# A change to a kernel

A Trainium2 kernel in raw Bass. Each change is traced through the code before it is run; then its result is given, and at the end why.

## The inputs

From the reference program:

~~~python
D_MODEL = 1024
BATCH = 1
SEQ = 512
DEPTH = 2
N_MIXERS = 2
SB_HEADS = 16
SB_HEAD_DIM = D_MODEL // SB_HEADS
SB_BLOCK = 128
RET_HEADS = 4
RET_QK_DIM = D_MODEL // RET_HEADS
RET_V_DIM = 2 * D_MODEL // RET_HEADS
RET_CHUNK = 128
ROPE_BASE = 10000.0
MLP_HIDDEN = 4 * D_MODEL
RMS_EPS = 1e-6
GN_EPS = 1e-6
N_SB_LAYERS = (DEPTH + N_MIXERS - 1) // N_MIXERS
N_RET_LAYERS = DEPTH // N_MIXERS
F32 = jnp.float32
DEPTH_2 = 1
CHUNK = 64
EPS = 1e-6
ATT_HEADS = 8
ATT_KV_HEADS = 2
ATT_HEAD_DIM = 64
IDX_HEADS = 8
IDX_HEAD_DIM = 64
TOPK_MAX = 256
Q_BLOCK = 128
MLSTM_HEADS = 4
MLSTM_QK_DIM = 64
MLSTM_V_DIM = 128
CONV_WIDTH = 4
MIX_A = ATT_HEADS * ATT_HEAD_DIM
MIX_B = MLSTM_HEADS * MLSTM_V_DIM
D_FF = 2816
D_IN = sum(SPLIT_WIDTHS)
_drawn_inputs = setup_inputs
def setup_inputs(seed=0):
    out = dict(first_inputs(seed))
    for name, value in second_inputs(seed + 1).items():
        if name != "x":
            out[name + "_2"] = value
    return out
def setup_inputs(seed=0):
    import zlib
    import numpy as np
    out = dict(_drawn_inputs(seed))
    spreads = {}
    factors = {'ffn1_norm_2': 5.055,
     'mix_norm_2': 3.714,
     'q_norm_2': 27.159,
     'k_norm_2': 27.619,
     'idx_k_norm_2': 26.335,
     'conv_b_2': 5.229,
     'b_i_2': 200.0,
     'b_f_2': 39.256,
     'm_head_norm_2': 47.407,
     'ffn2_norm_2': 21.759}
    for name, (base, spread) in spreads.items():
        noise = np.random.default_rng([zlib.crc32(name.encode()), seed]).standard_normal(out[name].shape)
        drawn = base * np.exp(spread * noise) if base else spread * noise
        out[name] = __import__('jax').numpy.asarray(drawn.astype(out[name].dtype))
    for name, factor in factors.items():
        out[name] = (out[name] * factor).astype(out[name].dtype)
    return out
~~~

## The kernel

This version passes the check below. Parts that the changes do not touch are left out, as marked.

~~~python
from contextlib import ExitStack
import numpy as np
import concourse.bass as bass
from concourse import mybir
F32 = mybir.dt.float32
F32R = mybir.dt.float32r
ALU = mybir.AluOpType
ACT = mybir.ActivationFunctionType
AX_X = mybir.AxisListType.X
SBUF_BYTES = 224 * 1024 - 32
ARENA_BYTES = 124032
P = 128
T = 512
TB = T // P
D = 1024
DC = D // P
KC = 8
# ... lines 18 to 46 left out
RUN_AT, N_BLOCKS = {}, 0
for _name, _count in (("sb", 3 * DC), ("sb_out", DC), ("mlp0", 2 * DC * len(MLP_GROUPS)),
# ... lines 49 to 53 left out
    RUN_AT[_name] = N_BLOCKS
    N_BLOCKS += _count
# ... lines 56 to 60 left out
ATT_FROM, ATT_UNITS = slot_of("GATE"), 4 * TB
# ... lines 62 to 106 left out
def pairs(eng, first, blocks, body, step=2, peel=False):
    turns = blocks // step
    assert turns * step == blocks and step % 2 == 0
    if turns == 1 or peel:
        body((first, None), None)
    if turns == 1:
        return
    with eng.Fori(int(peel), turns) as t:
        body((first, t * (step // 2)), t)
# ... lines 116 to 119 left out
def build(nc, stream, params, tables, tables_ret, tables_mix, x_in, out):
    with ExitStack() as ctx:
        where = [(nc.sbuf_base + 63) // 64 * 64]
        def sb(name, shape, dt=F32, over=None):
            size = int(np.prod(shape[1:])) * 4
            spot = where[0] if over is None else over
            t = nc.alloc_sbuf_tensor_at(name, shape, dt, offset=spot)
            if over is None:
                where[0] += (size + 31) // 32 * 32
            return t
        def sem(name):
            return ctx.enter_context(nc.semaphore(name))
        x_hi = sb("x_hi", [P, DC, T], F32R)
        x_lo = sb("x_lo", [P, DC, T], F32R)
        w_hi = sb("w_hi", [P, 2, KC, P], F32R)
        w_lo = sb("w_lo", [P, 2, KC, P], F32R)
        arena = where[0]
        top = arena + ARENA_BYTES
        where[0] = top
        h = sb("h", [P, DC, T])
        raw = sb("raw", [P, 2, KC, P])
        prm = sb("prm", [P, n_param + ML_QK])
        tab = sb("tab", [P, 4, P])
        ident, neg_tri, strict, head_mean = (tab[:, i] for i in range(4))
        ones = sb("ones", [P, 4, P])
        mean_d, mean_v, one, neg_one = (ones[:, i] for i in range(4))
        eps_mean_d = neg_one
        eps = sb("eps", [P, 2])
        g_both = sb("g_both", [P, 2 * DC])
        std = sb("std", [P, T])
        rstd = sb("rstd", [P, T], over=top - T * 4)
        u_sum = rstd
# ... lines 152 to 157 stand in the diff
            return prm[0:rows, c:c + 1]
        where[0] = arena
        u_hi = sb("u_hi", [P, 2, KC, T], F32R)
        u_lo = sb("u_lo", [P, 2, KC, T], F32R)
        u_act = sb("u_act", [P, T])
        u = sb("u", [P, 2, T])
        sq_new = sb("sq_new", [P, T])
        std_final = sb("std_final", [P, T])
        inv_final = sb("inv_final", [P, T])
        where[0] = arena
        x_tok = sb("x_tok", [P, TB, D])
        where[0] = arena
        o_hi = sb("o_hi", [P, DC, T], F32R)
        o_lo = sb("o_lo", [P, DC, T], F32R)
        sb_q = sb("sb_q", [P, T])
        sb_k = sb("sb_k", [P, T])
        sb_v = sb("sb_v", [P, T])
        sb_vt = sb("sb_vt", [P, 2, TB, P])
        q_hi = sb("q_hi", [P, 2, T], F32R)
        q_lo = sb("q_lo", [P, 2, T], F32R)
        k_hi = sb("k_hi", [P, 2, 2, T], F32R)
        k_lo = sb("k_lo", [P, 2, 2, T], F32R)
        z_ex = sb("z_ex", [P, 2, Z_COLS])
        z_sp = sb("z_sp", [P, 2, Z_COLS])
        sp_hi = sb("sp_hi", [P, 2, Z_COLS], F32R)
        sp_lo = sb("sp_lo", [P, 2, Z_COLS], F32R)
        tab_r = sb("tab_r", [P, 3, P], F32R)
        neg_one_r = sb("neg_one_r", [P, P], F32R)
        ident_r, neg_tri_r, strict_r = (tab_r[:, i] for i in range(3))
        where[0] = arena
        y_hi = sb("y_hi", [P, 2 * DC, T], F32R)
        y_lo = sb("y_lo", [P, 2 * DC, T], F32R)
# ... lines 190 to 194 left out
        r_v = sb("r_v", [P, TB, RET_V])
# ... lines 196 to 198 left out
        r_sum, r_rstd = xn[:, 0], xn[:, 1]
        v_mean = sb("v_mean", [P, 2, TB])
# ... lines 201 to 206 left out
        m_v = sb("m_v", [P, ML_HEADS, TB, ML_V + 1])
# ... lines 208 to 224 left out
        a_v = sb("a_v", [P, TB, P])
# ... lines 226 to 230 left out
        tab_mix = sb("tab_mix", [P, 6, P])
        later_keys, mean_h = tab_mix[:, 4], tab_mix[:, 5]
        ident_m = sb("ident_m", [P, P], F32R)
        iw = sb("iw", [P, TB, IDX_HEADS])
        stat = sb("stat", [P, 6, 2 * ATT_UNITS])
        m_a = sb("m_a", [P, 2, TB, ML_HEADS])
        m_st = sb("m_st", [P, 9, 2, 2])
        g_kq = sb("g_kq", [P, 1])
        assert where[0] <= top - T * 4
        yb_hi = sb("yb_hi", [P, 4, T], F32R, over=arena)
        yb_lo = sb("yb_lo", [P, 4, T], F32R, over=arena + 4 * T * 4)
        gates = sb("gates", [P, 2 * DC, T], over=arena + 8 * T * 4)
        ya_hi = sb("ya_hi", [P, 4, T], F32R, over=mg_at - 8 * T * 4)
        ya_lo = sb("ya_lo", [P, 4, T], F32R, over=mg_at - 4 * T * 4)
        g_hi = sb("g_hi", [P, T], F32R, over=mg_at - 5 * T * 4)
        g_lo = sb("g_lo", [P, T], F32R, over=mg_at - 4 * T * 4)
        mg_hi = sb("mg_hi", [P, DC, T], F32R, over=mg_at)
        mg_lo = sb("mg_lo", [P, DC, T], F32R, over=mg_at + DC * T * 4)
        tab_mix_r = sb("tab_mix_r", [P, 6, P], F32R, over=tab_mix_at)
        g_raw, n_sq, v_raw = n_std[:, 1], rstd, std
        q_sq = [xn[:, 0], xn[:, 1], n_sq[:], n_std[:, 0]]
        def mix_out(s):
            name, c = MIX_ORDER[s]
            if name in ("G", "IK", "V"):
                return {"G": g_raw, "IK": ik[:], "V": v_raw[:]}[name]
            return {"IQ": iq, "MX": mx, "MV": mv, "MO": mo, "K": xn, "Q": aq, "GATE": gates}[name][:, c]
        ps = ctx.enter_context(nc.psum_tensor("ps", [P, 8, T], F32))
        GEMM_BANK = 6
        def gemm_bank(n):
            return (AHEAD_BANK if ahead(n) else GEMM_BANK) + slot(n)
        def bank_cols(first, count):
            return ps[:].rearrange("p a b -> p (a b)")[:, first:first + count]
        def z_of(i):
            return ps[:, 3 * i:3 * i + 3].rearrange("p a b -> p (a b)")
        raw_full = [sem("raw_full_0"), sem("raw_full_1")]
        hi_done = sem("hi_done")
        lo_done = sem("lo_done")
        mm_done = sem("mm_done")
        bank_free = [sem("bank_free_0"), sem("bank_free_1")]
        made = {}
        def sig(name):
            if name not in made:
                made[name] = sem(name)
            return made[name]
        block = ctx.enter_context(nc.Block())
        @block.sync
        def _(sp):
            sp.dma_start(x_tok[:], x_in.rearrange("(b p) d -> p b d", p=P)).then_inc(sig("x_in"), 16)
            sp.dma_start(tab[:], tables).then_inc(sig("tables_in"), 16)
            sp.dma_start(prm[:, 0:n_param], params).then_inc(sig("tables_in"), 16)
            def load(n):
                sp.wait_ge(lo_done, number(n, 1))
                sp.dma_start(raw[:, slot(n)], stream[bass.ds(number(n), 1)].rearrange(
                    "a p (k m) -> p (a k) m", m=P)).then_inc(raw_full[slot(n)], 16)
            def load_as(n, block):
                sp.wait_ge(lo_done, n + 1)
                sp.dma_start(raw[:, n % 2], stream[block].rearrange("p (k m) -> p k m", m=P)).then_inc(raw_full[n % 2], 16)
            def load_halves(n, block, half):
                sp.wait_ge(lo_done, n + 1)
                cols = slice(half * KC // 2 * P, (half + 1) * KC // 2 * P)
                sp.dma_start(raw[:, n % 2].rearrange("p (a k) m -> p a (k m)", a=2),
                             stream[block:block + 2, :, cols].rearrange("a p f -> p a f")).then_inc(raw_full[n % 2], 16)
            def load_two(n, _):
                load(n)
                load(later(n, 1))
            def load_run(first, last):
                if first % 2:
                    load(first)
                    first += 1
                pairs(sp, first, (last - first) // 2 * 2, load_two)
                if (last - first) % 2:
                    load(last - 1)
            load_run(0, RUN_AT["ret"] - DC)
            sp.wait_ge(sig("ul_done"), HIDDEN // P)
            sp.dma_start(tab_ret[:], tables_ret).then_inc(sig("tables_ret_in"), 16)
            load_run(RUN_AT["ret"] - DC, RUN_AT["mlp1"] + DC)
            sp.wait_ge(mm_done, RUN_AT["mlp1"] + 2 + 1)
            sp.dma_start(tab_mix[:], tables_mix).then_inc(sig("tables_mix_in"), 16)
            load_run(RUN_AT["mlp1"] + DC, RUN_AT["mix"])
            for s, (name, c) in enumerate(MIX_ORDER):
                load_as(RUN_AT["mix"] + s, RUN_AT["mix"] + MIX_STREAM[name] + c)
# ... lines 312 to 320 stand in the diff
                if place_of(n)[1] is None and number(n) >= N_BLOCKS:
                    return
                act.wait_ge(raw_full[slot(n)], turn(n, 1) * 16)
                act.wait_ge(mm_done, number(n, 1))
                nc.scalar.activation(w_hi[:, slot(n)], raw[:, slot(n)], ACT.Copy).then_inc(hi_done, 1)
            def product(n):
                act.wait_ge(mm_done, number(n, 3))
                return ps[:, gemm_bank(n)]
            def freed(n):
                act.wait_ge(bank_free[slot(n)], turn(n, 2))
            def chunk(k, c):
                name, first = NORMS[k]
                if first is not None:
                    freed(first + c)
                else:
                    act.wait_ge(sig("h_in"), c + 1)
                if k == N_FFN1:
                    nc.scalar.activation(x_hi[:, c], h[:, c], ACT.Copy, scale=g_both[:, c:c + 1]).then_inc(sig("xh_done"), 1)
                    for norm, gain in ((N_FINAL, 1.0), (N_FFN1, col("g_final", c))):
                        if c >= 1:
                            act.wait_ge(sig("sum_done"), square_at(norm, c - 1) + 1)
                        nc.scalar.activation(xn[:, norm - N_FINAL], h[:, c], ACT.Square, scale=gain).then_inc(sig("sq_done"), 1)
                    return
                nc.scalar.activation(x_hi[:, c], h[:, c], ACT.Copy, scale=col(name, c)).then_inc(sig("xh_done"), 1)
                if c >= 2:
                    act.wait_ge(sig("sum_done"), k * DC + c - 1)
                nc.scalar.activation(xn[:, c % 2], h[:, c], ACT.Square).then_inc(sig("sq_done"), 1)
            def root(k):
                act.wait_ge(sig("ms_done"), norm_turn(k))
                if k == N_FINAL:
                    nc.scalar.activation(std_final[:], ps[:, 4], ACT.Sqrt, bias=eps[:, 0:1]).then_inc(sig("std_done"), 1)
                else:
# ... lines 353 to 356 left out
            split_hi(0)
            for c in range(DC):
                chunk(N_MIX0, c)
            split_hi(1)
            root(N_MIX0)
            split_hi(2)
            split_hi(3)
            nc.scalar.preload_act_table_set("natural_log_exp_and_others")
            def q_split(p):
                act.wait_ge(bank_free[slot(3 * p)], turn(3 * p, 2))
                nc.scalar.activation(q_hi[:, p % 2], sb_q[:], ACT.Copy).then_inc(sig("qh_done"), 1)
            def k_split(p):
                act.wait_ge(bank_free[slot(3 * p + 1)], turn(3 * p + 1, 2))
                for i in range(2):
                    rows = slice(i * SB_DIM, (i + 1) * SB_DIM)
                    nc.scalar.activation(k_hi[rows, p % 2, i], sb_k[rows], ACT.Copy).then_inc(sig("kh_done"), 1)
# ... lines 373 to 380 left out
            def sb_sp_hi(hd):
                act.wait_ge(sig("sp_done"), hd + 1)
                nc.scalar.activation(sp_hi[:, hd % 2], z_sp[:, hd % 2], ACT.Copy).then_inc(sig("sph_done"), 1)
            def sb_weight(hd):
                act.wait_ge(sig("cum_done"), hd + 1)
                nc.scalar.activation(z_ex[:, hd % 2], z_of(hd % 2)[:, 0:Z_COLS], ACT.Exp).then_inc(sig("a_done"), 1)
            def sb_o_hi(hd):
                rows = slice(hd % 2 * SB_DIM, (hd % 2 + 1) * SB_DIM)
                act.wait_ge(sig("av_done"), hd + 1)
                nc.scalar.activation(o_hi[rows, hd // 2], ps[rows, 3 * (hd % 2)], ACT.Copy).then_inc(sig("oh_done"), 1)
            q_split(0)
            k_split(0)
            for p in range(DC):
                a, b = 2 * p, 2 * p + 1
                n = 3 * (p + 1)
                if p:
                    sb_o_hi(a - 2)
                split_hi(n + 1)
                if p + 1 < DC:
                    q_split(p + 1)
                    split_hi(n + 2)
                sb_exp(a)
                if p:
                    sb_weight(b - 2)
                sb_sp_hi(a)
                if p + 1 < DC:
                    split_hi(n + 3)
                    k_split(p + 1)
                if p:
                    sb_o_hi(b - 2)
                sb_weight(a)
                sb_exp(b)
                sb_sp_hi(b)
            sb_o_hi(2 * DC - 2)
            sb_weight(2 * DC - 1)
            sb_o_hi(2 * DC - 1)
            def high_ahead(first, blocks):
# ... lines 418 to 424 stand in the diff
                    chunk(k, c)
                chunk(k, DC - 1)
                split_hi(first + DC + 1)
            ahead_of_norm(RUN_AT["sb_out"], N_MLP0)
            def hidden_hi(t, scale, plus, done, group):
                act.wait_ge(sig("u_done"), done)
                nc.scalar.activation(flat(u_hi[:, group % 2, at(t, scale, plus)]), u[:, plus],
                                     ACT.Copy).then_inc(sig("uh_done"), 1)
            def mlp(first, chunks_before, norm, next_norm):
                def up(n, t, group, before):
                    for i in range(2):
                        split_hi(later(n, i + 2))
                        if t is None and i == 0 and group == 0:
                            root(norm)
                        done = before + i + 1 if t is None else t * 2 + (before + i + 1)
                        m = later(n, i)
                        freed(m)
                        nc.scalar.activation(u[:, i], u_act[:], ACT.Square).then_inc(sig("u_done"), 1)
                        hidden_hi(t, 2, i, done, group)
                groups(MLP_GROUPS, first, chunks_before, 1, up, next_norm)
            def ffn(first, chunks_before, norm, next_norm):
                def up(n, t, group, before):
                    split_hi(later(n, 2))
                    if t is None and group == 0:
                        root(norm)
                        if norm == N_FFN1:
                            root(N_FINAL)
                    freed(n)
                    nc.scalar.activation(u_act[:], u_act[:], ACT.Silu).then_inc(sig("silu_done"), 1)
                    split_hi(later(n, 3))
                    hidden_hi(t, 1, 0, before + 1 if t is None else t + (before + 1), group)
                groups(FFN_GROUPS, first, chunks_before, 2, up, next_norm)
            def groups(sizes, first, chunks_before, per_chunk, up, next_norm):
                n = first
                for g in range(len(sizes) + 1):
                    if g < len(sizes):
                        before = chunks_before + sum(sizes[:g])
                        pairs(act, n, sizes[g] * per_chunk, lambda m, t: up(m, t, g, before), peel=(g == 0))
# ... lines 463 to 468 stand in the diff
            mlp(RUN_AT["mlp0"], 0, N_MLP0, N_MIX1)
            def count(t, scale, plus):
                return plus if t is None else t * scale + plus
            def r_centre(t, i):
                act.wait_ge(sig("vmean_done"), count(t, 2, 2 * i + 2))
                for kb in range(TB):
                    nc.scalar.activation(r_v[:, kb], r_v[:, kb], ACT.Identity, bias=v_mean[:, 1, kb:kb + 1]).then_inc(
                        sig("vcen_done"), 1)
            def r_square(t, i):
                for e in range(4):
                    act.wait_ge(sig("rav_done"), count(t, 4, 4 * i + e + 1))
                    nc.scalar.activation(r_o[:, e], ps[:, e], ACT.Square).then_inc(sig("rsq_done"), 1)
            def r_root(t, i):
                act.wait_ge(sig("rvar_done"), count(t, 1, i + 1))
                nc.scalar.activation(std[:], ps[:, 5], ACT.Sqrt, bias=eps[:, 0:1]).then_inc(sig("rstd_in"), 1)
            def r_silu(n, e):
                freed(n)
                nc.scalar.activation(r_g[:, e], r_g[:, e], ACT.Silu).then_inc(sig("rgate_done"), 1)
            def r_high(t, i):
                for e in range(4):
                    act.wait_ge(sig("ry_done"), count(t, 4, 4 * i + e + 1))
                    nc.scalar.activation(flat(y_hi[:, at(t, 4, 4 * i + e)]), r_o[:, e],
                                         ACT.Copy).then_inc(sig("yh_done"), 1)
            def r_head(n, t):
                for m in range(12):
                    split_hi(later(n, m + 2))
                    if m == 0:
                        r_centre(t, 0)
                    if m == 3:
                        r_square(t, 0)
                    if m == 5:
# ... lines 500 to 503 left out
            def r_last(first):
                i = RET_HEADS - 1
                for m in range(RET_G + DC):
                    split_hi(first + m + 2)
# ... lines 508 to 517 left out
            for j in range(RET_QKV):
                split_hi(RUN_AT["ret"] + j + 2)
                if j == 0:
                    root(N_MIX1)
            pairs(act, RUN_AT["ret"] + RET_QKV, 12 * (RET_HEADS - 1), r_head, step=12)
# ... lines 523 to 531 left out
            def key_square(g):
                freed(n0 + slot_of("K", g))
                act.wait_ge(sig("hms_done"), 1 + g)
                nc.scalar.activation(n_sq[:], xn[:, g], ACT.Square).then_inc(sig("hsq_done"), 1)
# ... lines 536 to 550 left out
            def gate_high():
                act.wait_ge(sig("grow_done"), 5)
                nc.scalar.activation(g_hi[0:ML_HEADS], g_max[:], ACT.Copy).then_inc(sig("ghi_done"), 1)
            def gate_columns():
                act.wait_ge(sig("ma_in"), 1)
                rows = ps[:, 5, 0:2 * TB * ML_HEADS].rearrange("p (a b f) -> p a b f", a=2, b=TB)
                nc.scalar.activation(m_a[:, 0], rows[:, 0], ACT.Copy).then_inc(sig("ma_done"), 1)
# ... lines 558 to 563 left out
            def values_moved(c):
                act.wait_ge(sig("vt_mix"), 1 + c)
                nc.scalar.activation(m_v[:, c, :, 0:ML_V], ps[:, 5].rearrange("p (b f) -> p b f", b=TB),
                                     ACT.Copy).then_inc(sig("vt_moved"), 1)
# ... lines 568 to 570 left out
            def head_qk(h):
                act.wait_ge(sig("mqk_done"), h + 1)
                nc.scalar.activation(m_qk[0:ML_QK, 0], ps[0:ML_QK, 0], ACT.Copy, scale=ML_QK ** -0.5).then_inc(sig("mq_moved"), 1)
                nc.scalar.activation(m_qk[0:ML_QK, 1], ps[0:ML_QK, 1], ACT.Copy).then_inc(sig("mq_moved"), 1)
# ... lines 575 to 582 left out
            def head_square(h):
# ... lines 584 to 586 left out
                for tb in range(TB):
# ... lines 588 to 594 left out
            def out_high(h):
                act.wait_ge(sig("my_done"), h + 1)
                nc.scalar.activation(yb_hi[:, h], m_y[:], ACT.Copy).then_inc(sig("yb_hi_done"), 1)
            def query_square(c):
# ... lines 599 to 601 left out
                elif c == 2:
# ... lines 603 to 609 left out
            def att_values():
                act.wait_ge(sig("vt_mix"), 5)
                nc.scalar.activation(a_v[:].rearrange("p b f -> p (b f)"), ps[:, 5], ACT.Copy).then_inc(sig("vt_moved"), 1)
# ... lines 613 to 620 left out
            def att_turned(u):
# ... lines 622 to 625 left out
                nc.scalar.activation(p_t[:, u % 2, :, 0:seen], ps[:, 2:4, 0:seen], ACT.Copy).then_inc(sig("pt_done"), 1)
            def att_scaled(u):
# ... lines 628 to 632 left out
                for i in range(2):
                    cols = slice((2 * c + i) * ATT_DIM, (2 * c + i + 1) * ATT_DIM)
                    nc.scalar.activation(o_q[:, cols], ps[:, 4, cols], ACT.Copy,
                                         scale=stat[:, 3, 2 * u + i:2 * u + i + 1]).then_inc(sig("aout_done"), 1)
            def att_high(tb):
                act.wait_ge(sig("yat_done"), tb + 1)
                nc.scalar.activation(ya_hi[:, :, tb * P:(tb + 1) * P], ps[:, 5].rearrange("p (c f) -> p c f", c=4),
                                     ACT.Copy).then_inc(sig("ya_hi_done"), 1)
# ... lines 641 to 646 left out
            for s in range(MIX_SLOTS + DC):
                split_hi(n0 + s + 2)
# ... lines 649 to 679 left out
                    out_root(head_at(s, 3))
                if head_at(s, 4) is not None:
                    out_high(head_at(s, 4))
                if s in (18, 19):
                    key_square(s - 18)
                if s in (19, 20):
                    head_root(s - 18, 5)
                if s == 22:
                    query_square(0)
                    query_square(1)
                if s == 23:
                    query_square(2)
                    query_square(3)
                if s == 24:
                    query_root()
                if s == ATT_FROM:
                    att_values()
                if unit_at(s, 2) is not None:
                    att_scaled(unit_at(s, 2))
                if unit_at(s, 1) is not None:
                    att_turned(unit_at(s, 1))
                if unit_at(s, 0) is not None:
                    att_exp(unit_at(s, 0))
                if unit_at(s, 3) is not None and unit_at(s, 3) % 4 == 3:
                    att_high(unit_at(s, 3) // 4)
                if s == MIX_SLOTS:
                    gate_sigmoid(1)
                if s == MIX_SLOTS + 1:
                    gate_sigmoid(0)
                if s >= MIX_SLOTS + 4:
                    for m in (2 * (s - MIX_SLOTS - 4), 2 * (s - MIX_SLOTS - 4) + 1):
# ... lines 711 to 721 stand in the diff
            dve.sem_inc(bank_free[0], 1)
            dve.sem_inc(bank_free[1], 1)
            dve.sem_inc(sig("rn_done"), 1)
            def split_lo(n):
                if place_of(n)[1] is None and number(n) >= N_BLOCKS:
                    return
                dve.wait_ge(hi_done, number(n, 1))
                nc.vector.tensor_tensor(w_lo[:, slot(n)], raw[:, slot(n)], w_hi[:, slot(n)].bitcast(F32),
                                        ALU.subtract).then_inc(lo_done, 1)
            def product(n):
                dve.wait_ge(mm_done, number(n, 3))
                return ps[:, gemm_bank(n)]
            def count(t, scale, plus):
                return plus if t is None else t * scale + plus
            def scaled(n, dst, scale=1.0, op=ALU.mult):
                nc.vector.scalar_tensor_tensor(out=dst, in0=product(n), scalar=scale, in1=inv[:], op0=op,
                                               op1=ALU.mult).then_inc(bank_free[slot(n)], 1)
            split_norms = [k for k in range(len(NORMS)) if k != N_FINAL]
            def low(k, c):
                dve.wait_ge(sig("xh_done"), split_norms.index(k) * DC + c + 1)
                gain = g_both[:, c:c + 1] if k == N_FFN1 else col(NORMS[k][0], c)
                nc.vector.scalar_tensor_tensor(out=x_lo[:, c], in0=h[:, c], scalar=gain,
                                               in1=x_hi[:, c].bitcast(F32), op0=ALU.mult,
                                               op1=ALU.subtract).then_inc(sig("xl_done"), 1)
            def inverse(k):
                made = (inv_final, std_final) if k == N_FINAL else (inv, std)
                dve.wait_ge(sig("std_done"), norm_turn(k))
                nc.vector.reciprocal(made[0][:], made[1][:]).then_inc(sig("inv_done"), 1)
                dve.wait_ge(sig("inv_done"), norm_turn(k))
            for c in range(DC):
                dve.wait_ge(sig("x_turned"), c + 1)
# ... lines 753 to 827 left out
            def residual(first, blocks, scale=1.0):
                def two(n, t):
# ... lines 830 to 832 left out
                if first + blocks == N_BLOCKS:
                    pairs(dve, first, blocks - 2, two)
                    for i in range(2):
                        add_product(N_BLOCKS - 2 + i, h[:, blocks - 2 + i], scale)
                else:
                    pairs(dve, first, blocks, two)
# ... lines 839 to 854 left out
            def hidden_lo(t, scale, plus, done, group):
                dve.wait_ge(sig("uh_done"), done)
                nc.vector.tensor_tensor(flat(u_lo[:, group % 2, at(t, scale, plus)]), u[:, plus],
                                        flat(u_hi[:, group % 2, at(t, scale, plus)]).bitcast(F32),
# ... lines 859 to 890 left out
            def groups(sizes, first, chunks_before, per_chunk, up, scale, next_norm, of_final=False):
                n = first
                for g in range(len(sizes) + 1):
                    if g < len(sizes):
                        before = chunks_before + sum(sizes[:g])
                        pairs(dve, n, sizes[g] * per_chunk, lambda m, t: up(m, t, g, before), peel=(g == 0))
                        n += sizes[g] * per_chunk
                    if g == len(sizes) and next_norm is not None:
                        residual_of_norm(n, next_norm, scale)
                    elif g == 1 and of_final:
# ... lines 901 to 903 left out
                    elif g >= 1:
# ... lines 905 to 940 left out
            def r_values(t, i, j):
                dve.wait_ge(sig("rvt_done"), count(t, 4, 4 * i + j + 1))
                nc.vector.tensor_copy(r_v[:, :, j * P:(j + 1) * P],
                                      ps[:, 4].rearrange("p (b f) -> p b f", b=TB)).then_inc(sig("rv_done"), 1)
# ... lines 945 to 949 left out
            def r_decay(t, i):
                dve.wait_ge(sig("rs_done"), count(t, 1, i + 1))
                for kb in range(TB):
# ... lines 953 to 1031 left out
            pairs(dve, first + RET_QKV, 12 * (RET_HEADS - 1), r_head, step=12)
# ... lines 1033 to 1040 left out
            def moved(n):
                dve.wait_ge(bank_free[slot(n)], turn(n, 2))
# ... lines 1043 to 1047 left out
            def idx_weights():
                dve.wait_ge(sig("iw_turned"), 1)
                nc.vector.tensor_scalar(iw[:], ps[:, 5].rearrange("p (b f) -> p b f", b=TB)[:, :, GATE_IW:GATE_IW + IDX_HEADS],
# ... lines 1051 to 1082 left out
            def conv(c):
                def tap(i):
                    return col("conv_w", c * CONV + i)
                moved(n0 + slot_of("MX", c))
# ... lines 1087 to 1198 left out
            def gated(j):
# ... lines 1200 to 1212 left out
                if j >= 4:
                    moved(n)
# ... lines 1215 to 1222 left out
            for s in range(MIX_SLOTS + DC):
# ... lines 1224 to 1227 left out
                elif s < MIX_SLOTS:
# ... lines 1229 to 1258 left out
                if s in (20, 21):
                    g = s - 20
                    step("gkq_done", 1)
                    head_norm(1 + g, xn[:, g], [k_pad[0:ATT_DIM, 0, g], k_pad[ATT_DIM:P, 1, g]], g_kq[:])
# ... lines 1263 to 1270 left out
                if TOPK_FROM <= s < TOPK_FROM + (TB - 1) * TOPK_SLOTS:
# ... lines 1272 to 1278 left out
        def _(pool):
# ... lines 1280 to 1297 left out
            def add_square(k, c):
                total, square = (sq_sum, xn[:, c % 2]) if k not in (N_FINAL, N_FFN1) else (
                    (sq_sum, sq_new)[k - N_FINAL], xn[:, k - N_FINAL])
# ... lines 1301 to 1306 left out
            for k in range(len(NORMS)):
# ... lines 1308 to 1316 left out
                elif k != N_FFN1:
# ... lines 1318 to 1320 left out
        def _(pe):
            pe.sem_inc(mm_done, 2)
            def bank_is_free(n):
                if ahead(later(n, -2)):
                    pe.wait_ge(bank_free[slot(n)], turn(n))
                elif not ahead(n):
                    pe.wait_ge(bank_free[slot(n)], turn(n, 1))
            def dense(n, hi, lo, kc=KC):
                pe.wait_ge(hi_done, number(n, 1))
                bank_is_free(n)
                s = slot(n)
                for k in range(kc):
                    for i, x in enumerate((hi, lo)):
                        nc.tensor.matmul(ps[:, gemm_bank(n)], w_hi[:, s, k], x(k), start=(k == 0 and i == 0), stop=False)
                pe.wait_ge(lo_done, number(n, 3))
                for k in range(kc):
                    last = nc.tensor.matmul(ps[:, gemm_bank(n)], w_lo[:, s, k], hi(k), start=False, stop=(k == kc - 1))
                last.then_inc(mm_done, 1)
            def count(t, scale, plus):
                return plus if t is None else t * scale + plus
            def of_x(n):
                dense(n, lambda k: x_hi[:, k], lambda k: x_lo[:, k])
# ... lines 1343 to 1369 left out
            def turn_block(dst, src):
                return nc.tensor.transpose(dst, src, ident)
            pe.wait_ge(sig("x_in"), 16)
            pe.wait_ge(sig("tables_in"), 32)
            for c in range(DC):
                if c >= 4:
                    pe.wait_ge(sig("h_in"), c - 3)
                for b in range(TB):
                    last = turn_block(ps[:, c % 4, b * P:(b + 1) * P], x_tok[:, b, c * P:(c + 1) * P])
                last.then_inc(sig("x_turned"), 1)
            pe.wait_ge(sig("consts"), 6)
            def moved(n):
                pe.wait_ge(bank_free[slot(n)], turn(n, 2))
            def sb_turn(p):
                moved(3 * p + 2)
                for b in range(TB):
                    last = turn_block(ps[:, 2, b * P:(b + 1) * P], sb_v[:, b * P:(b + 1) * P])
# ... lines 1387 to 1405 left out
            def sb_sums(hd):
# ... lines 1407 to 1409 left out
                for kb in range(TB):
                    for jb in range(kb, TB):
                        c = S_AT[kb] + (jb - kb) * P
                        part = slice(S_AT[jb], S_AT[jb] + seen_by(jb))
                        for sp in (sp_hi, sp_lo):
                            last = nc.tensor.matmul(z[:, c:c + seen_by(jb)], neg_tri_r if jb == kb else neg_one_r[:],
                                                    sp[:, i, part], start=False, stop=(jb == TB - 1 and sp is sp_lo),
                                                    skip_group_check=True)
                last.then_inc(sig("cum_done"), 1)
            def sb_out(hd):
                p, i = divmod(hd, 2)
                pe.wait_ge(sig("a_done"), hd + 1)
                for kb in range(TB):
                    c = S_AT[kb]
                    last = nc.tensor.matmul(ps[:, 3 * i, kb * P:T], sb_vt[:, p % 2, kb], z_ex[:, i, c:c + seen_by(kb)],
                                            start=(kb == 0), stop=(kb == TB - 1), skip_group_check=True)
# ... lines 1426 to 1458 left out
                sb_sums(a)
                sb_scores(b)
                if p + 1 < DC:
                    of_x(n + 2)
                else:
                    of_o(o_first + 1, early)
                sb_out(a)
            late = range(SB_EARLY, DC - 1)
            of_o(o_first, late)
            of_o(o_first + 1, late)
            sb_sums(2 * DC - 1)
            sb_out(2 * DC - 1)
            of_o(o_first, (DC - 1,))
            of_o(o_first + 1, (DC - 1,))
            def run(first, blocks, hi, lo, kc=KC):
                def two(n, _):
                    dense(n, hi, lo, kc)
                    dense(later(n, 1), hi, lo, kc)
                pairs(pe, first, blocks, two)
            run(o_first + 2, DC - 2, lambda k: o_hi[:, k], lambda k: o_lo[:, k])
            def groups(sizes, first, chunks_before, per_chunk, norm):
                n = first
                for g in range(len(sizes) + 1):
                    if g < len(sizes):
                        new = 4 if g == 0 else 0
                        if g == 0:
                            of_new_x(n, norm)
                            for i in range(1, new):
                                of_x(n + i)
                        run(n + new, sizes[g] * per_chunk - new, lambda k: x_hi[:, k], lambda k: x_lo[:, k])
                        n += sizes[g] * per_chunk
# ... lines 1490 to 1496 stand in the diff
            def r_turn(n, j):
                moved(n)
                for b in range(TB):
                    last = turn_block(ps[:, 4, b * P:(b + 1) * P], r_t[:, j % 2, b * P:(b + 1) * P])
                last.then_inc(sig("rvt_done"), 1)
            def r_scores(t, i):
                pe.wait_ge(sig("rot_done"), count(t, 2, 2 * i + 2))
                pe.wait_ge(sig("rn_done"), count(t, 4, 4 * i + 1))
                for kb in (0, 1, 3, 2):
                    c = S_AT[kb]
                    for k in range(2):
                        last = nc.tensor.matmul(s_flat[:, c:c + seen_by(kb)], r_k[:, k, kb * P:(kb + 1) * P], r_q[:, k, kb * P:T],
                                                start=(c % T == 0 and k == 0), stop=(k == 1), skip_group_check=True)
                last.then_inc(sig("rs_done"), 1)
            def r_out(t, i):
                pe.wait_ge(sig("rp_done"), count(t, 4, 4 * i + 4))
                pe.wait_ge(sig("vcen_done"), count(t, 4, 4 * i + 4))
                for e in range(4):
                    for kb in range(TB):
                        c = S_AT[kb]
                        last = nc.tensor.matmul(ps[:, e, kb * P:T], r_v[:, kb, e * P:(e + 1) * P], r_p[:, c:c + seen_by(kb)],
                                                start=(kb == 0), stop=(kb == TB - 1))
                    last.then_inc(sig("rav_done"), 1)
            def r_variance(t, i):
                pe.wait_ge(sig("rsum_done"), count(t, 3, 3 * i + 3))
                nc.tensor.matmul(ps[:, 5], mean_v, r_sum, start=True, stop=True).then_inc(sig("rvar_done"), 1)
            def r_head(n, t):
                for m in range(12):
                    of_x(later(n, m))
                    if m == 0:
                        r_scores(t, 0)
# ... lines 1528 to 1535 left out
            def r_last(first):
# ... lines 1537 to 1542 left out
                for c in range(DC):
                    if c == 0:
                        pe.wait_ge(sig("yl_done"), DC)
                    dense(first + RET_G + c, lambda k: y_hi[:, k], lambda k: y_lo[:, k])
# ... lines 1547 to 1560 left out
            pairs(pe, first + RET_QKV, 12 * (RET_HEADS - 1), r_head, step=12)
            r_last(RUN_AT["ret_out"] - RET_G)
            pe.wait_ge(sig("yl_done"), 2 * DC)
            run(RUN_AT["ret_out"] + DC, DC, lambda k: y_hi[:, DC + k], lambda k: y_lo[:, DC + k])
# ... lines 1565 to 1568 left out
            def turn_chunk(src):
                for b in range(TB):
                    last = turn_block(ps[:, 5, b * P:(b + 1) * P], src[:, b * P:(b + 1) * P])
                return last
            def head_mean_of(j, bank):
# ... lines 1574 to 1576 left out
                elif j == 2:
                    pe.wait_ge(sig("hstd_done"), 2)
                nc.tensor.matmul(ps[:, bank], head_mean, n_sq[:], start=True, stop=True).then_inc(sig("hms_done"), 1)
            def gate_turn():
                pe.wait_ge(sig("grow_done"), 5)
                pe.wait_ge(sig("iw_done"), 1)
                for j, rows in enumerate((g_a, g_lf)):
                    for b in range(TB):
                        c = (j * TB + b) * ML_HEADS
# ... lines 1586 to 1588 left out
            def idx_logits(i):
                tb, first, heads = logits_unit(i)
                seen = (tb + 1) * P
                if i == 0:
                    pe.wait_ge(sig("hn_done"), 2)
                    pe.wait_ge(sig("mix_set"), 4)
                    moved(n0 + slot_of("IQ", 2))
                    moved(n0 + slot_of("IQ", 3))
# ... lines 1597 to 1603 left out
            def values_turn(c):
                moved(n0 + slot_of("MV", c))
                if c == 0:
                    pe.wait_ge(sig("ma_done"), 2)
                elif c == 2:
# ... lines 1609 to 1644 left out
            def head_num(h):
                pe.wait_ge(sig("mw_done"), h + 1)
                pe.wait_ge(sig("vt_moved"), h + 1)
                for tb in range(TB):
# ... lines 1649 to 1654 left out
            def head_turn(h):
# ... lines 1656 to 1658 left out
                elif h == 1:
                    pe.wait_ge(sig("vt_moved"), 4)
                elif h == 2:
# ... lines 1662 to 1664 left out
                for b in range(TB):
                    last = turn_block(ps[:, 5, b * P:(b + 1) * P], m_h[:, b // 2, b % 2])
                last.then_inc(sig("myt_done"), 1)
            def query_means():
                pe.wait_ge(sig("qsq_done"), 4)
                pe.wait_ge(sig("mw_done"), ML_HEADS)
                for c in range(4):
                    for tb in range(TB):
# ... lines 1673 to 1689 left out
            def att_turn(u):
# ... lines 1691 to 1693 left out
                for i in range(2):
                    for kb in range(u // 4 + 1):
                        part = slice(kb * P, (kb + 1) * P)
                        last = turn_block(ps[:, 2 + i, part], s_m[:, u % 2, i, part])
# ... lines 1698 to 1719 left out
            def of_pair(j):
# ... lines 1721 to 1728 left out
                if j == 4:
                    pe.wait_ge(sig("ya_lo_done"), TB)
# ... lines 1731 to 1737 left out
            for s in range(MIX_SLOTS + DC):
                if s == 0:
                    of_new_x(n0, N_MIX)
                elif s < MIX_SLOTS:
# ... lines 1742 to 1744 left out
                if s == 1:
                    moved(n0)
                    turn_chunk(g_raw).then_inc(sig("iw_turned"), 1)
                if s == 2:
                    head_mean_of(0, 4)
                if s == 6:
                    gate_turn()
                for i in LOGITS_AT.get(s, ()):
                    idx_logits(i)
                if s in VALUES_AT:
                    values_turn(VALUES_AT[s])
                if head_at(s, 0) is not None:
                    head_qk(head_at(s, 0))
                if head_at(s, 1) is not None:
                    head_max(head_at(s, 1))
                    head_scores(head_at(s, 1))
                if head_at(s, 2) is not None:
                    head_num(head_at(s, 2))
                if head_at(s, 4) is not None:
                    head_turn(head_at(s, 4))
                if s in (19, 20):
                    head_mean_of(s - 18, 5)
                if s == 24:
                    query_means()
                if s == ATT_FROM:
                    moved(n0 + slot_of("V"))
                    pe.wait_ge(sig("my_done"), ML_HEADS)
                    turn_chunk(v_raw).then_inc(sig("vt_mix"), 1)
                if unit_at(s, 3) is not None and unit_at(s, 3) % 4 == 3:
                    att_join(unit_at(s, 3) // 4)
                if unit_at(s, 1) is not None:
                    att_turn(unit_at(s, 1))
                if unit_at(s, 2) is not None:
                    att_out(unit_at(s, 2))
                if unit_at(s, 0) is not None:
# ... lines 1780 to 1794 stand in the diff
    out[:part.shape[0] // P] = part.reshape(-1, P, part.shape[1])
    return out
def weight_stream(a):
    blocks = []
    def take(w, c, row=0, chunks=KC):
        blocks.append(weight_block(w, slice(row * P, (row + chunks) * P), slice(c * P, (c + 1) * P)))
    sb_in = a["w_sb_in"][0]
    for p in range(DC):
        for which in range(3):
            take(sb_in, which * DC + p)
    for m in range(DC):
        take(a["w_sb_out"][0], m)
    def mlp(ups, down, sizes):
        for g in range(len(sizes) + 1):
            if g < len(sizes):
                for m in range(sum(sizes[:g]), sum(sizes[:g + 1])):
                    for up in ups:
                        take(up, m)
            if g >= 1:
                for m in range(DC):
                    take(down, m, sum(sizes[:g - 1]), sizes[g - 1])
    mlp([a["w_mlp_up"][0]], a["w_mlp_down"][0], MLP_GROUPS)
    ret = a["w_ret_in"][0]
    def qkv(hd):
        for c in (2 * hd, 2 * hd + 1, DC + 2 * hd, DC + 2 * hd + 1):
            take(ret, c)
        for e in range(4):
            take(ret, 2 * DC + 4 * hd + e)
    qkv(0)
    for hd in range(RET_HEADS):
        if hd + 1 < RET_HEADS:
            qkv(hd + 1)
# ... lines 1827 to 1836 left out
    def pick(cols):
        blocks.append(w_in[:, np.asarray(cols)].reshape(KC, P, P))
# ... lines 1839 to 1861 left out
    assert len(blocks) == N_BLOCKS
    return np.ascontiguousarray(np.stack(blocks).transpose(0, 2, 1, 3).reshape(N_BLOCKS, P, KC * P))
# ... lines 1864 to 1916 left out
~~~

## The check

Each version is built for the chip and then run in the instruction-level simulator with its race detector on. The run must end, and the outputs must be finite and agree with the reference within bounds. A version can fail by a data race, a semaphore race, a deadlock, NaN or inf, wrong values, a read of memory that it has not written, or a refusal by the build. The simulator fills memory that was never written with NaN and refuses most reads of bytes that still belong to an earlier tile.

## Change 1, to the kernel above

~~~diff
--- before.py
+++ after.py
@@ -152,6 +152,7 @@
         sq_sum = rstd
         inv = sb("inv", [P, T])
         xn = sb("xn", [P, 2, T])
+        out_tok = xn
         assert where[0] <= SBUF_BYTES
         def col(name, i=0, rows=P):
             c = PARAMS[name][0] + i
@@ -312,9 +313,7 @@
             for j in range(DC):
                 load_halves(RUN_AT["proj"] + j, RUN_AT["proj"] + 2 * (j % 4), 1 if j < 4 else 0)
             load_run(RUN_AT["w_out"], N_BLOCKS)
-            sp.wait_ge(sig("out_ready"), 2 * TB)
-            sp.dma_start(out.rearrange("(b p) d -> p b d", p=P), x_tok[:]).then_inc(sig("stored"), 16)
-            sp.wait_ge(sig("stored"), 16)
+            sp.wait_ge(sig("stored"), 16 * DC)
         @block.scalar
         def _(act):
             def split_hi(n):
@@ -418,7 +417,7 @@
                 def two(n, _):
                     split_hi(later(n, 2))
                     split_hi(later(n, 3))
-                pairs(act, first, blocks - 2 if first + blocks == N_BLOCKS else blocks, two)
+                pairs(act, first, blocks, two)
             def ahead_of_norm(first, k):
                 for c in range(DC - 1):
                     split_hi(first + c + 2)
@@ -463,6 +462,13 @@
                         n += sizes[g] * per_chunk
                     if g == len(sizes) and next_norm is not None:
                         ahead_of_norm(n, next_norm)
+                    elif g == len(sizes):
+                        for c in range(DC):
+                            if c + 2 < DC:
+                                split_hi(n + c + 2)
+                            if c:
+                                out_chunk(c - 1)
+                        out_chunk(DC - 1)
                     elif g >= 1:
                         high_ahead(n, DC)
                         n += DC
@@ -711,11 +717,15 @@
                         act.wait_ge(sig("mg_done"), m + 1)
                         nc.scalar.activation(mg_hi[:, m], gates[:, 2 * m], ACT.Copy).then_inc(sig("mg_hi_done"), 1)
             ahead_of_norm(RUN_AT["w_out"], N_FFN2)
+            def out_chunk(c):
+                act.wait_ge(sig("out_turned"), c + 1)
+                if c >= 2:
+                    act.wait_ge(sig("stored"), 16 * (c - 1))
+                nc.scalar.activation(out_tok[:, c % 2], ps[:, c % 2], ACT.Copy).then_inc(sig("out_ready"), 1)
+                act.wait_ge(sig("out_ready"), c + 1)
+                nc.scalar.dma_start(out.rearrange("(b p) d -> p b d", p=P)[:, :, c * P:(c + 1) * P],
+                                    out_tok[:, c % 2].rearrange("p (b f) -> p b f", b=TB)).then_inc(sig("stored"), 16)
             ffn(RUN_AT["ffn2"], 2 * HIDDEN // P + D_FF // P, N_FFN2, None)
-            for i in range(2 * TB):
-                act.wait_ge(sig("out_turned"), i + 1)
-                nc.scalar.activation(x_tok[:, i // 2, (i % 2) * T:(i % 2 + 1) * T], ps[:, i % 4], ACT.Copy).then_inc(
-                    sig("out_ready"), 1)
         @block.vector
         def _(dve):
             dve.sem_inc(lo_done, 2)
@@ -1490,7 +1500,14 @@
                     if g >= 1:
                         b = (g - 1) % 2
                         pe.wait_ge(sig("ul_done"), chunks_before + sum(sizes[:g]))
-                        run(n, DC, lambda k: u_hi[:, b, k], lambda k: u_lo[:, b, k], sizes[g - 1])
+                        if n + DC < N_BLOCKS:
+                            run(n, DC, lambda k: u_hi[:, b, k], lambda k: u_lo[:, b, k], sizes[g - 1])
+                        else:
+                            for c in range(DC):
+                                dense(n + c, lambda k: u_hi[:, b, k], lambda k: u_lo[:, b, k], sizes[g - 1])
+                                if c:
+                                    out_turn(c - 1)
+                            out_turn(DC - 1)
                         n += DC
             groups(MLP_GROUPS, RUN_AT["mlp0"], 0, 1, N_MLP0)
             s_flat = ps[:, 0:3].rearrange("p a b -> p (a b)")
@@ -1780,15 +1797,14 @@
                     att_scores(unit_at(s, 0))
             pe.wait_ge(sig("mg_lo_done"), DC)
             run(RUN_AT["w_out"], DC, lambda k: mg_hi[:, k], lambda k: mg_lo[:, k])
+            def out_turn(c):
+                moved(N_BLOCKS - DC + c)
+                if c >= 2:
+                    pe.wait_ge(sig("out_ready"), c - 1)
+                for b in range(TB):
+                    last = turn_block(ps[:, c % 2, b * P:(b + 1) * P], h[:, c, b * P:(b + 1) * P])
+                last.then_inc(sig("out_turned"), 1)
             groups(FFN_GROUPS, RUN_AT["ffn2"], 2 * HIDDEN // P + D_FF // P, 2, N_FFN2)
-            moved(N_BLOCKS - 2)
-            moved(N_BLOCKS - 1)
-            for i in range(2 * TB):
-                if i >= 4:
-                    pe.wait_ge(sig("out_ready"), i - 3)
-                for q in range(4):
-                    last = turn_block(ps[:, i % 4, q * P:(q + 1) * P], h[:, i % 2 * 4 + q, i // 2 * P:(i // 2 + 1) * P])
-                last.then_inc(sig("out_turned"), 1)
 def weight_block(w, rows, cols):
     out = np.zeros((KC, P, P), np.float32)
     part = w[rows, cols]
~~~

### Trace

1. Hunks in order.
 - `out_tok = xn` gives the `[P, 2, T]` tile outside the arena a second name.
 - SP drops the single store from `x_tok` and keeps `sp.wait_ge(sig("stored"), 16 * DC)`, which is 128.
 - `high_ahead` always covers `blocks`.
 - ACT `groups` gets a last branch: `split_hi(n + c + 2)` for c below 6, then `out_chunk(c - 1)`.
 - ACT gains `out_chunk`: waits on `out_turned` and `stored`, copies PSUM bank c % 2 to `out_tok[:, c % 2]`, then issues a DMA that adds 16 to `stored`. The old tail of eight copies goes.
 - PE `groups`: the last eight blocks run as `dense` followed by `out_turn(c - 1)`.
 - PE gains `out_turn`: `moved`, a wait on `out_ready`, four transposes into bank c % 2, `out_turned`. The old tail goes.

2. Space and shapes. The alias adds no bytes. `out_tok[:, c % 2]` is `[P, 512]` fp32, viewed as `[P, 4, 128]`. The destination `out[:, :, c*P:(c+1)*P]` is also `[128, 4, 128]`. Block b of the transpose holds tokens b*128 to b*128+127 on partitions and the 128 features of chunk c in columns, so the store puts them where `out` wants them. The source is SBUF, the destination DRAM, fp32 on both sides, issued from the scalar queue: no cast and no PSUM operand, so the DMA is legal.

3. Who last used `xn` before `out_chunk(0)`? ACT wrote squares for N_FFN2, and Pool reads them in `add_square`. ACT runs `root(N_FFN2)` at the first FFN up block, which waits `ms_done`. That mean is formed from the sum that Pool builds from those squares. The printed FFN steps use `u_act`, `u` and `u_hi`, not `xn`. The Pool body is partly left out, and so is the code that raises `ms_done`; the wait chain likely gives the order.

4. Do the weight splits still count right? Before, `pairs` covered `blocks - 2 = 6` splits, n+2 to n+7. Now c = 0..5 gives n+2 to n+7, the same six. `high_ahead` is no longer called with the final run, so its simplified length is sound.

5. Can ACT and PE wait on each other? Write F = N_BLOCKS - 8.
 - c = 0: ACT splits F+2. PE runs `dense(F)`.
 - c = 1: ACT splits F+3, which needs blocks up to F+1 multiplied; PE runs `dense(F+1)` before `out_turn(0)`. ACT then waits `out_turned >= 1`. PE's `moved(F)` needs DVE's add of F. Even if DVE makes both low splits F+2 and F+3 first, both high splits have been issued.
 - c = 4: ACT splits F+6, then `out_chunk(3)`. PE has `dense(F+4)`, then `out_turn(3)`, needing the add of F+3. A DVE pair at F+2 may want highs F+4 and F+5; both are already issued.
 - c = 7: no split; `out_chunk(6)`, then `out_chunk(7)`. PE does `dense(F+7)`, `out_turn(6)`, `out_turn(7)`.
 The pair body on DVE is left out, but neither natural order inside it makes a cycle.

6. PSUM banks. The final dense blocks use `gemm_bank`, printed as 6 plus slot unless `ahead(n)`; the definition of `ahead` is left out. The turns use banks 0 and 1. For c >= 2 PE waits `out_ready >= c - 1`: c = 2 needs 1, the ACT read of bank 0; c = 7 needs 6, the read of chunk 5 in bank 1. ACT reads after `out_turned >= c + 1`. Reader and writer of each bank alternate properly.

7. Is `h[:, c]` final when PE reads it? `moved(F + c)` waits `bank_free[slot]` at `turn(n, 2)`, the wait the removed tail used for its last two blocks before reading `h`. DVE's later adds touch other chunks of `h`. The body of `add_product` is left out; the old tail relied on the same increment following the residual write.

8. `out_ready` on ACT itself: the copy increments it, then `act.wait_ge(sig("out_ready"), c + 1)` holds the DMA issue. Only ACT increments it, one at a time, so value c + 1 means copy c is complete. The DMA's read of fresh bytes is ordered.

9. Can `stored` identify the DMA whose slot is about to be overwritten? Run it.
 - c = 0: copy to slot 0, DMA 0 issued (+16).
 - c = 1: no wait on `stored`. Copy to slot 1, DMA 1 issued (+16). Nothing before this required DMA 0 to be complete.
 - c = 2: `act.wait_ge(sig("stored"), 16 * (c - 1))` is `>= 16`, meant to say that DMA 0 has finished reading slot 0. DMA 0 and DMA 1 may both be in flight.
 The 128-partition outer dim gives k = 16, so each DMA posts sixteen separate +1 writes. A value of 16 can be fifteen from DMA 0 and one from DMA 1. The Trainium skill, on why a DMA increments by 16, states just this case: two DMAs in flight on one semaphore let an intermediate threshold pass before the earlier has fully landed, and it asks for one semaphore per in-flight slot.

10. Does the queue close it? Both DMAs go out on the scalar queue. The Trainium skill's page on DMA says completion is not FIFO per issuing engine, so DMA 1's share on one engine may end before DMA 0's share on another. Nor does any other wait help: `out_turned >= 2` and `out_ready` follow only compute. ACT does not wait for DMA 0 before issuing DMA 1.

11. Middle and last trips. c = 4 waits for 48 with DMA 3 also able to be in flight; c = 7 waits for 96 with DMA 6 in flight. The same ambiguity holds for c = 2..7. The consequence would be an ACT copy into `out_tok[:, 0]` while DMA 0 still reads it. SP's wait for 128 is the total of all eight and is unambiguous.

12. Contrast with other DMA semaphores. `raw_full` is one per slot, and a load waits `lo_done` for the previous user of its slot, which itself waited for that slot's DMA. `tables_in` carries two DMAs, but its printed PE wait is for the whole 32. Neither supports an intermediate wait with two outstanding DMAs.

13. Weighing: values, banks, shapes and the split order hold. The fault is the shared `stored` semaphore, first met at c = 2, where different increments can satisfy the wait for 16. The overwrite of `out_tok` is its consequence, possible only on some schedules; the ambiguous wait is there on all. The forecast is a semaphore race. The remaining doubt is whether the detector treats DMAs of one queue as finishing in order.

Verdict before the run: it fails with a semaphore race (chance of passing: 21 in 100).

### Result

The version failed with a semaphore race.

~~~text
SemaphoreRace: Activation (I-2795) waits for semaphore $112 stored >= 16, which can be met by Activation (I-2782) (incremented it to 16) and also by Activation (I-2789) (incremented it to 32): on hardware the wait may pass after either.
~~~

## Trying a fix

Step 9 found this fault: I-2782 and I-2789, incrementing `stored` to 16 and 32, are chunks 0 and 1's stores; I-2795 is chunk 2's wait. One semaphore per `out_tok` slot repairs it; no printed DMA semaphore elsewhere repeats the slip.

~~~diff
--- before.py
+++ after.py
@@ -314,5 +314,6 @@
                 load_halves(RUN_AT["proj"] + j, RUN_AT["proj"] + 2 * (j % 4), 1 if j < 4 else 0)
             load_run(RUN_AT["w_out"], N_BLOCKS)
-            sp.wait_ge(sig("stored"), 16 * DC)
+            for i in range(2):
+                sp.wait_ge(sig(f"stored_{i}"), 16 * (DC // 2))
         @block.scalar
         def _(act):
@@ -721,9 +722,9 @@
                 act.wait_ge(sig("out_turned"), c + 1)
                 if c >= 2:
-                    act.wait_ge(sig("stored"), 16 * (c - 1))
+                    act.wait_ge(sig(f"stored_{c % 2}"), 16 * (c // 2))
                 nc.scalar.activation(out_tok[:, c % 2], ps[:, c % 2], ACT.Copy).then_inc(sig("out_ready"), 1)
                 act.wait_ge(sig("out_ready"), c + 1)
                 nc.scalar.dma_start(out.rearrange("(b p) d -> p b d", p=P)[:, :, c * P:(c + 1) * P],
-                                    out_tok[:, c % 2].rearrange("p (b f) -> p b f", b=TB)).then_inc(sig("stored"), 16)
+                                    out_tok[:, c % 2].rearrange("p (b f) -> p b f", b=TB)).then_inc(sig(f"stored_{c % 2}"), 16)
             ffn(RUN_AT["ffn2"], 2 * HIDDEN // P + D_FF // P, N_FFN2, None)
         @block.vector
~~~

Each slot's store is issued only after the wait for that slot's previous store, so only one is outstanding per semaphore. Chunks 2 and 3 wait for 16, 4 and 5 for 32, 6 and 7 for 48; SP waits for 64 on each. The patch adds one semaphore and no SBUF bytes. The remaining risk is a fault hidden behind this one, in the left-out Pool use of `xn` or the DVE residual order; both look sound. Chance of passing: 88 in 100.

The patched version passed the check.

The run confirms that two counters, `stored_0` and `stored_1`, remove the semaphore race and that nothing hidden behind it fails this check; the patched version was not run on a chip. The patch cures the fault. Each wait still leaves the other slot's store free to be in flight, so it gives up no overlap and no part of the change. The printed code shows no other place to mend.

## Why change 1 failed

The deciding rule is that an increment which a wait does not count, but with which it could be met before those it counts have all landed, must be ordered after the wait or after the increments it counts. The second store's increments were ordered after neither. The Trainium skill's DMA page agrees: completion is not FIFO per issuing engine.

Before the change one store used `stored`, and its wait for 16 was the whole total.

A chip could be harmed too: the chunk 2 copy may overwrite bytes DMA 0 has yet to read, giving wrong output (not run).

The trace in hindsight. The forecast was right, and by the real cause. Step 9 decided it, and step 10 rightly ruled out queue order as a cure. Step 11's thresholds recount correctly: 48 at c = 4, 96 at c = 7. Step 1 is wrong to say that SP keeps its wait for 128: the change raised that wait from 16 to 128. Step 13's doubt about whether the detector treats one queue's DMAs as finishing in order is settled for this wait: it does not order the two stores' increments of `stored`. Steps 3, 5, 6 and 7 leaned in part on left-out bodies (Pool, the DVE pair, `ahead`, `add_product`). The patched version keeps the aliased `out_tok`, the banks and the split order, so the check found nothing wrong in them.

To carry over. At each wait for at least a count, look for increments of the same semaphore that the wait does not count. Each is safe if it is ordered after the wait or after the counted increments. If it is ordered after neither, and the wait could be met with it before the counted ones have all landed, order it so, wait for the whole total, or give it a semaphore of its own, as the patch does with one per slot.
